# A change to a kernel

A Trainium2 kernel in raw Bass. Each change is traced through the code before it is run; then its result is given, and at the end why.

## The inputs

From the reference program:

~~~python
D_MODEL = 1024
BATCH = 1
SEQ = 256
DEPTH = 2
CHUNK = 64
Q_BLOCK = 128
N_A_LAYERS = DEPTH // 2
N_B_LAYERS = DEPTH - N_A_LAYERS
CONV_WIDTH = 31
N_HEADS = 8
QK_NOPE_DIM = 128
QK_ROPE_DIM = 64
QK_DIM = QK_NOPE_DIM + QK_ROPE_DIM
V_HEAD_DIM = 128
KV_LORA_RANK = D_MODEL // 4
Q_LORA_RANK = 3 * KV_LORA_RANK // 2
ROPE_THETA = 10000.0
SOFTMAX_SCALE = QK_DIM ** -0.5
N_GROUPS = 4
EXPERTS_PER_GROUP = 8
N_EXPERTS = N_GROUPS * EXPERTS_PER_GROUP
TOP_K_IN_GROUP = 2
D_EXPERT = D_MODEL // 2
EPS = 1e-6
MASK_VALUE = -1e30
kernel_name = "conv_mla_yoco_hier_moe_block"
_drawn_inputs = setup_inputs
def setup_inputs(seed: int = 0) -> dict:
    key = jax.random.key(seed)
    ks = iter(jax.random.split(key, 40))
    def nrm(shape, scale):
        return jax.random.normal(next(ks), shape, jnp.float32) * scale
    def gain(shape):
        return 1.0 + nrm(shape, 0.05)
    D, NA, NB, L = D_MODEL, N_A_LAYERS, N_B_LAYERS, DEPTH
    x = nrm((BATCH, SEQ, D), 1.0)
    offsets = jax.random.randint(next(ks), (BATCH, 1), 0, 64) * CHUNK
    positions = (jnp.arange(SEQ, dtype=jnp.int32)[None, :] + offsets).astype(jnp.int32)
    return {
        "x": x,
        "positions": positions,
        "a_norm_g": gain((NA, D)),
        "a_pw1_w": nrm((NA, D, 2 * D), D ** -0.5),
        "a_pw1_b": nrm((NA, 2 * D), 0.01),
        "a_dw_w": nrm((NA, CONV_WIDTH, D), CONV_WIDTH ** -0.5),
        "a_dw_b": nrm((NA, D), 0.01),
        "a_ln_g": gain((NA, D)),
        "a_ln_b": nrm((NA, D), 0.01),
        "a_pw2_w": nrm((NA, D, D), D ** -0.5),
        "a_pw2_b": nrm((NA, D), 0.01),
        "kv_norm_g": gain((D,)),
        "w_dkv": nrm((D, KV_LORA_RANK), D ** -0.5),
        "kv_latent_g": gain((KV_LORA_RANK,)),
        "w_kr": nrm((D, QK_ROPE_DIM), D ** -0.5),
        "w_ukv": nrm((KV_LORA_RANK, N_HEADS * (QK_NOPE_DIM + V_HEAD_DIM)), KV_LORA_RANK ** -0.5),
        "k_norm_g": gain((QK_DIM,)),
        "b_norm_g": gain((NB, D)),
        "w_dq": nrm((NB, D, Q_LORA_RANK), D ** -0.5),
        "q_latent_g": gain((NB, Q_LORA_RANK)),
        "w_uq": nrm((NB, Q_LORA_RANK, N_HEADS * QK_DIM), Q_LORA_RANK ** -0.5),
        "q_norm_g": gain((NB, QK_DIM)),
        "w_o": nrm((NB, N_HEADS * V_HEAD_DIM, D), (N_HEADS * V_HEAD_DIM) ** -0.5),
        "ffn_norm_g": gain((L, D)),
        "w_group": nrm((L, D, N_GROUPS), D ** -0.5),
        "b_group": nrm((L, N_GROUPS), 0.01),
        "w_router": nrm((L, D, N_EXPERTS), D ** -0.5),
        "b_router": nrm((L, N_EXPERTS), 0.01),
        "w_gate_up": nrm((L, N_EXPERTS, D, 2 * D_EXPERT), D ** -0.5),
        "w_down": nrm((L, N_EXPERTS, D_EXPERT, D), D_EXPERT ** -0.5),
    }
def setup_inputs(seed=0):
    import zlib
    import numpy as np
    out = dict(_drawn_inputs(seed))
    spreads = {}
    factors = {'a_pw1_b': 4.057,
     'a_ln_b': 4.956,
     'a_pw2_b': 2.751,
     'kv_latent_g': 2.836,
     'k_norm_g': 4.324,
     'b_norm_g': 3.982,
     'q_latent_g': 3.818,
     'q_norm_g': 3.104,
     'b_group': 3.074,
     'b_router': 3.521}
    for name, (base, spread) in spreads.items():
        noise = np.random.default_rng([zlib.crc32(name.encode()), seed]).standard_normal(out[name].shape)
        drawn = base * np.exp(spread * noise) if base else spread * noise
        out[name] = jnp.asarray(drawn.astype(out[name].dtype))
    for name, factor in factors.items():
        out[name] = (out[name] * factor).astype(out[name].dtype)
    return out
~~~

## The kernel

This version passes the check below. Parts that the changes do not touch are left out, as marked.

~~~python
from contextlib import ExitStack
import numpy as np
import concourse.bass as bass
from concourse import mybir
ALU = mybir.AluOpType
ACT = mybir.ActivationFunctionType
F32 = mybir.dt.float32
F32R = mybir.dt.float32r
I32 = mybir.dt.int32
AX_X = mybir.AxisListType.X
P = 128
EPS = 1e-6
# ... lines 13 to 20 left out
def trunk_kernel(nc: bass.Bass, a, out):
    _, S, D = a["x"].shape
    L, NE, _, FF2 = a["w_gate_up"].shape
    F = FF2 // 2
    TT = S // P
    KD = D // P
    KF = F // P
    CW = a["a_dw_w"].shape[1]
    PAD = CW - 1
# ... lines 30 to 37 left out
    EG = NE // GROUPS
    NR = GROUPS + NE
    PASSES = -(-S // CAP)
    QUADS = NE // SIDE
    ROUNDS = QUADS * (PASSES - 1) + 1
    HALF = 512
    assert TT == 2 and D == 2 * HALF and NOPE == P and DV == P and QUAD == P and KF * P == F and NE == 32
    with ExitStack() as ctx:
        def sb(name, shape, dt=F32):
            return ctx.enter_context(nc.sbuf_tensor(name, shape, dt))
        def sem(name):
            return ctx.enter_context(nc.semaphore(name))
        bank = [ctx.enter_context(nc.psum_tensor(f"bank{i}", [P, HALF], F32)) for i in range(8)]
# ... lines 51 to 69 left out
        NC_ = PASSES * NE + SIDE
        ident = sb("ident", [P, P])
        upto = sb("upto", [P, P])
        ones = sb("ones", [P, P])
        eps_c = sb("eps_c", [P, 1])
        warm = sb("warm", [P, 1])
        ang = sb("ang", [P, TT, HR])
        cols = sb("cols", [P, P])
        dwT = sb("dwT", [P, KD, CW])
        iota_i = sb("iota_i", [P, CAP], I32)
        iota = sb("iota", [P, CAP])
# ... lines 81 to 86 stand in the diff
        inv_freq = sb("inv_freq", [P, HR])
        pos_i = sb("pos_i", [P, TT], I32)
        pos_f = sb("pos_f", [P, TT])
        cos = sb("cos", [P, TT, HR])
        sin = sb("sin", [P, TT, HR])
        ss = sb("ss", [P, 4])
        rms = sb("rms", [P, 4])
# ... lines 94 to 102 left out
        em = sb("em", [P, TT, NE])
        eeq = sb("eeq", [P, TT, NE])
        oh1 = sb("oh1", [P, TT, NE])
        oh2 = sb("oh2", [P, TT, NE])
# ... lines 107 to 111 left out
        picked = sb("picked", [P, TT, NE])
        slot = sb("slot", [P, TT, NC_])
        cmx = sb("cmx", [P, 1 + PASSES])
        rounds_i = sb("rounds_i", [P, 1], I32)
# ... lines 116 to 153 left out
        diag = spot(2 * UNIT, CW, P)
        dw_rows = spot(moe0, D)
        pw2_b_row = spot(moe0 + D, D)
        rows_a = spot(moe0 + 2 * D, P)
# ... lines 158 to 163 left out
        block_of_buffered = [b for b in range(len(SUMS)) for _ in range(CW - SUMS[b][3] - 2)]
# ... lines 165 to 195 left out
        early_rows, late_rows = [], []
        for loads, at, parts in (
            (early_rows, 0, (("a_norm_g", a["a_norm_g"][0], KD), ("pw1_b", a["a_pw1_b"][0], 2 * KD), ("dw_b", a["a_dw_b"][0], KD))),
            (late_rows, 4 * KD, (
                ("ln_g", a["a_ln_g"][0], KD), ("ln_b", a["a_ln_b"][0], KD), ("kv_norm_g", a["kv_norm_g"], KD),
                ("b_norm_g", a["b_norm_g"][0], KD), ("ffn_norm_g0", a["ffn_norm_g"][0], KD), ("ffn_norm_g1", a["ffn_norm_g"][1], KD),
                ("kv_latent_g", a["kv_latent_g"], RKV // P), ("q_latent_g", a["q_latent_g"][0], RQ // P),
                ("k_gn", a["k_norm_g"][0:NOPE], 1), ("q_gn", a["q_norm_g"][0][0:NOPE], 1),
                ("ffn_norm_p0", a["ffn_norm_g"][0], KD), ("ffn_norm_p1", a["ffn_norm_g"][1], KD))),
        ):
            first = at
            for name, ap, n in parts:
                spots[name] = at
                if name.startswith("ffn_norm_p"):
                    for half in range(2):
                        loads.append((at - first + 4 * half, 4, ap[half * HALF:(half + 1) * HALF].rearrange("(p k) -> k p", k=4)))
                else:
                    loads.append((at - first, n, ap.rearrange("(k p) -> k p", p=P)))
                at += n
        N_EARLY, N_ROWS = 4 * KD, at
# ... lines 216 to 222 stand in the diff
        def slot_of(l, g):
            return slot_order[l][g % SLOTS]
        def slot_last(l, u):
            return slot_order[l][turn_last[u]]
        def landed_last(u, i):
            before = sum(1 for g in range(EARLY) if g % SLOTS == turn_last[u])
# ... lines 229 to 232 left out
        def col(name, k=0, n=1):
            return cols[:, spots[name] + k:spots[name] + k + n]
        def over(ap, n):
            return ap.unsqueeze(2).to_broadcast([P, ap.shape[1], n])
        def sc_junk(i, n):
            return arena[:, 9216 + i * HALF:9216 + i * HALF + n]
# ... lines 239 to 246 left out
        def wo_bank(j):
            return (6, 7, 2, 3)[j]
        def prob_block(n):
            if n < 2:
                return pT0[:, 4 * n:4 * n + 4, :]
            return pT1[:, 2 * (n - 2):2 * (n - 2) + 2, :, :].rearrange("p h k q -> p (h k) q")
# ... lines 253 to 258 stand in the diff
        cols_tr, cols_ready = sem("cols_tr"), sem("cols_ready")
        dve_step = sem("dve_step")
        rn_ready = sem("rn_ready")
        ssq, rms_ready, xn_ready, tr_done, xT_ready = sem("ssq"), sem("rms_ready"), sem("xn_ready"), sem("tr_done"), sem("xT_ready")
        h_ready = {i: sem(f"h_ready{i}") for i in (1, 3)}
        xT2_ready = sem("xT2_ready")
        pw1_done, sg_ready, u_ready, u_zero = sem("pw1_done"), sem("sg_ready"), sem("u_ready"), sem("u_zero")
        mean_set = sem("mean_set")
        tap_done, diag_ready, pe_conv_done = sem("tap_done"), sem("diag_ready"), sem("pe_conv_done")
        product_ready, pool_added, conv_dve, conv_act = sem("product_ready"), sem("pool_added"), sem("conv_dve"), sem("conv_act")
        mean_done, diff_ready = sem("mean_done"), sem("diff_ready")
        sq_ready, var_done, lstd_ready, dn_ready = sem("sq_ready"), sem("var_done"), sem("lstd_ready"), sem("dn_ready")
        c_ready, pw2_done, hb_ready = sem("c_ready"), sem("pw2_done"), sem("hb_ready")
        logits_done = sem("logits_done")
        gexp_in, gexp_ready, eexp_in, eexp_ready = sem("gexp_in"), sem("gexp_ready"), sem("eexp_in"), sem("eexp_ready")
        mask_ready, pos_done, rounds_ready = sem("mask_ready"), sem("pos_done"), sem("rounds_ready")
        count_done = sem("count_done")
        E = []
        for l in range(L):
            e = {n: sem(f"{n}_{l}") for n in (
                "gate_done", "used", "half_done", "pick_ready", "pw_ready", "g_done", "xs_ready", "silu_done", "hid_ready",
                "hT_done", "hidT_ready", "back_done", "pwT_ready", "y_ready", "s_done", "s_added")}
            e["unit_in"] = [sem(f"unit_in{i}_{l}") for i in range(SLOTS)]
            E.append(e)
        w_c, w_uq, w_ukv, w_o = sem("w_c"), sem("w_uq"), sem("w_ukv"), sem("w_o")
        ang_ready, trig = sem("ang_ready"), sem("trig")
        c_done, csq, crms_ready, cn_ready = sem("c_done"), sem("csq"), sem("crms_ready"), sem("cn_ready")
        ctr_done, cT_ready = sem("ctr_done"), sem("cT_ready")
        kvmm_done, kv_evac, qmm_done, q_evac = sem("kvmm_done"), sem("kv_evac"), sem("qmm_done"), sem("q_evac")
        kr_ready = sem("kr_ready")
        kss_ready, krms_ready, k_ready = sem("kss_ready"), sem("krms_ready"), sem("k_ready")
        qss_ready, qrms_ready, q_ready = sem("qss_ready"), sem("qrms_ready"), sem("q_ready")
        hd_tr, hd_dve, hd_act = sem("hd_tr"), sem("hd_dve"), sem("hd_act")
        sc_done, smax_ready, exp_done, p_ready = sem("sc_done"), sem("smax_ready"), sem("exp_done"), sem("p_ready")
        ptr_done, pT_dve, pT_act = sem("ptr_done"), sem("pT_dve"), sem("pT_act")
        o_done, o_dve, o_act, wo_done = sem("o_done"), sem("o_dve"), sem("o_act"), sem("wo_done")
        out_done = sem("out_done")
        block = ctx.enter_context(nc.Block())
        @block.sync
        def _(sp):
            x_t = a["x"][0].rearrange("(t p) d -> p t d", p=P)
            for t in range(TT):
                sp.dma_start(h[:, t, :], x_t[:, t, :]).then_inc(x_in[t], 16)
            pw1 = a["a_pw1_w"][0].rearrange("(k p) c -> p k c", p=P)
            def pw1_in(i):
                c0 = (i % 2) * D + (i // 2) * 2 * P
                sp.dma_start(pw1_sb[i], pw1[:, :, c0:c0 + 2 * P]).then_inc(w_pw1[i], 16)
            pw1_in(0)
            pw1_in(1)
            sp.dma_start(pw2_b_row, a["a_pw2_b"].to_broadcast([P, D])).then_inc(small_in, 16)
            sp.dma_start(inv_freq[:, :], a["inv_freq"].to_broadcast([P, HR])).then_inc(pos_in, 16)
            sp.dma_start(pos_i[:, :], a["positions"][0].rearrange("(t p) -> p t", p=P), allow_slow_non_contiguous=True).then_inc(pos_in, 16)
            for i in range(2, KD):
                pw1_in(i)
            for r, n, ap in late_rows:
                sp.dma_start(rows_b[r:r + n, :], ap, allow_slow_non_contiguous=True).then_inc(late_in, 16)
            for i in range(2):
                sp.dma_start(pw2_sb[i], a["a_pw2_w"][0].rearrange("(k p) c -> p k c", p=P)[:, :, i * HALF:(i + 1) * HALF]
                             ).then_inc(w_pw2[i], 16)
            for l in range(L):
                sp.dma_start(wr[:, l, :, 0:GROUPS], a["w_group"][l].rearrange("(k p) g -> p k g", p=P)).then_inc(small2_in, 16)
                sp.dma_start(wr[:, l, :, GROUPS:NR], a["w_router"][l].rearrange("(k p) g -> p k g", p=P)).then_inc(small2_in, 16)
                sp.dma_start(br[:, l, 0:GROUPS], a["b_group"][l:l + 1].to_broadcast([P, GROUPS])).then_inc(small2_in, 16)
                sp.dma_start(br[:, l, GROUPS:NR], a["b_router"][l:l + 1].to_broadcast([P, NE])).then_inc(small2_in, 16)
            sp.dma_start(qk_gr[:, 0, :], a["k_norm_g"][NOPE:QK].unsqueeze(0).to_broadcast([P, ROPE])).then_inc(small2_in, 16)
            sp.dma_start(qk_gr[:, 1, :], a["q_norm_g"][0:1, NOPE:QK].to_broadcast([P, ROPE])).then_inc(small2_in, 16)
            def unit_dma(l, slot, u, ex, blocks):
                src = a["w_gate_up"][l] if u < GU else a["w_down"][l]
                if blocks:
                    r0 = (u // SIDE) * HALF if u < GU else 0
                    src = src[bass.ds(ex + u % SIDE, 1), r0:r0 + HALF, :].rearrange("e (p k) c -> (e p) k c", k=4)
# ... lines 330 to 332 left out
                sp.dma_start(unit_sb[slot], src).then_inc(E[l]["unit_in"][slot], 16)
            def unit_free(e, n, u, blocks):
                sp.wait_ge(e["used"], UNITS * n + ((u // SIDE + 1) * SIDE if blocks else u + 1))
            def experts(l, first):
                e = E[l]
                for g in range(EARLY):
                    if g < SLOTS:
                        first(g)
# ... lines 341 to 343 left out
                sp.wait_ge(rounds_ready, l + 1)
                n_last = sp.value_load(rounds_i[0:1, 0:1], min_val=1, max_val=ROUNDS)
                with sp.Fori(0, n_last) as i:
# ... lines 347 to 352 left out
                return n_last
            def first_after_conv(g):
                if 1 <= g < 5:
                    sp.wait_ge(pw1_done, 2 * g)
                if g == 5:
                    sp.wait_ge(mean_done, 1)
                    sp.wait_ge(ang_ready, 1)
                if g == 7:
                    sp.wait_ge(pw2_done, 3)
                if g == 8:
                    sp.wait_ge(pw2_done, 4)
            last = experts(0, first_after_conv) + (QUADS - 2)
            unit_free(E[0], last, 6, True)
            sp.dma_start(w_dq_sb, a["w_dq"][0].rearrange("(k p) c -> p k c", p=P)).then_inc(w_c, 16)
            sp.dma_start(w_dkvr_sb[:, :, 0:RKV], a["w_dkv"].rearrange("(k p) c -> p k c", p=P)).then_inc(w_c, 16)
            sp.dma_start(w_dkvr_sb[:, :, RKV:RKV + ROPE], a["w_kr"].rearrange("(k p) c -> p k c", p=P)).then_inc(w_c, 16)
            sp.dma_start(w_uq_sb, a["w_uq"][0].rearrange("(k p) c -> p k c", p=P)).then_inc(w_uq, 16)
            unit_free(E[0], last, UNITS - 1, True)
            sp.dma_start(w_ukv_sb, a["w_ukv"].rearrange("(k p) c -> p k c", p=P)).then_inc(w_ukv, 16)
            sp.dma_start(w_o_sb, a["w_o"][0].rearrange("(k p) c -> p k c", p=P)).then_inc(w_o, 16)
            def first_after_attention(g):
                if g == 0:
                    sp.wait_ge(c_done, 4)
                if g == 1:
                    sp.wait_ge(qmm_done, 6)
# ... lines 378 to 383 stand in the diff
            for j in range(4):
                tt, hf = j // 2, j % 2
                sp.wait_ge(E[1]["s_added"], 4 * last + (j + 1))
                sp.dma_start(out_t[:, tt, hf * HALF:(hf + 1) * HALF], h[:, tt, hf * HALF:(hf + 1) * HALF]).then_inc(out_done, 16)
            sp.wait_ge(out_done, 64)
        @block.gpsimd
        def _(pool):
            nc.gpsimd.memset(ident[:, :], 0.0).then_inc(zeroed, 1)
# ... lines 392 to 394 left out
            nc.gpsimd.affine_select(out=ident[:, :], in_=ident[:, :], compare_op=ALU.not_equal, fill=1.0, base=0,
# ... lines 396 to 399 left out
            nc.gpsimd.memset(ones[:, :], 1.0).then_inc(const_ready, 1)
            nc.gpsimd.memset(eps_c[:, :], EPS).then_inc(const_ready, 1)
# ... lines 402 to 411 left out
            for b, (m, acc, other, w0) in enumerate(SUMS):
                for i in range(CW - w0):
# ... lines 414 to 419 left out
                        nc.gpsimd.tensor_tensor(dst, dst, product_buf(j % PRODUCTS), ALU.add).then_inc(pool_added, 1)
                        j += 1
                pool.wait_ge(pool_added, sums_done(b) - 1)
                nc.gpsimd.tensor_tensor(acc, acc, other, ALU.add).then_inc(pool_added, 1)
        @block.scalar
        def _(act):
# ... lines 426 to 432 stand in the diff
                act.wait_ge(x_in[t], 16)
                nc.scalar.activation(xn[:, t, :], h[:, t, :], ACT.Square, accum_out=ss[:, t:t + 1]).then_inc(a_ssq, 1)
                act.wait_ge(a_ssq, t + 1)
                nc.scalar.activation(rms[:, t:t + 1], ss[:, t:t + 1], ACT.Sqrt, scale=1.0 / D, bias=eps_c[:, :]).then_inc(a_rms, 1)
            def norm(i, added, base=0):
                for t in range(TT):
                    act.wait_ge(added, base + (2 * t + 2))
                    nc.scalar.activation(xn[:, t, :], h[:, t, :], ACT.Square,
# ... lines 441 to 447 stand in the diff
                b = 0
                while p >= CW - SUMS[b][3]:
                    p, b = p - (CW - SUMS[b][3]), b + 1
                m, acc, other, w0 = SUMS[b]
                w = w0 + p
                if p == 0:
# ... lines 454 to 462 left out
                if w == 0:
                    nc.scalar.activation(dst, u_sb[:, m, w:w + S], ACT.Identity, scale=dwT[:, m, w:w + 1],
                                         bias=col("dw_b", m)).then_inc(product_ready, 1)
                else:
                    nc.scalar.activation(dst, u_sb[:, m, w:w + S], ACT.Copy, scale=dwT[:, m, w:w + 1]).then_inc(product_ready, 1)
            for m in range(KD):
# ... lines 469 to 471 left out
                nc.scalar.activation(sg[:, m % 2, :], bank[4 + m % 4][:, S:2 * S], ACT.Sigmoid,
                                     bias=col("pw1_b", KD + m)).then_inc(sg_ready, 1)
                if m == KD - 1:
                    nc.scalar.activation(warm[:, :], eps_c[:, :], ACT.Sqrt)
                for _ in range((0, 10, 10, 10, 10, 10, 10, CW)[m]):
                    if (p := next(made, None)) is not None:
                        product(p)
                for _ in range((8, 0, 6, 6, 6, 6, 0, 0)[m]):
                    if (i := next(diags, None)) is not None:
                        nc.scalar.activation(diag[:, i, :], ident[:, :], ACT.Copy, scale=dwT[:, ON_PE, i:i + 1]).then_inc(diag_ready, 1)
# ... lines 482 to 488 left out
            for t in range(TT):
                act.wait_ge(var_done, t + 1)
                nc.scalar.activation(std_t[:, t * P:(t + 1) * P], bank[t][:, 0:P], ACT.Sqrt, bias=eps_c[:, :]).then_inc(lstd_ready, 1)
# ... lines 492 to 495 left out
            nc.scalar.activation(warm[:, :], eps_c[:, :], ACT.Sqrt)
            def experts(l):
# ... lines 498 to 506 left out
                nc.scalar.activation(warm[:, :], eps_c[:, :], ACT.Silu)
                def quad(n):
                    act.wait_ge(e["gate_done"], n + 1)
                    nc.scalar.activation(sil, bank[0][:, :], ACT.Silu).then_inc(e["silu_done"], 1)
                    act.wait_ge(e["hT_done"], n + 1)
                    nc.scalar.copy(hidT, bank[0][:, :].rearrange("p (k c) -> p k c", k=KF)).then_inc(e["hidT_ready"], 1)
                    act.wait_ge(e["back_done"], n + 1)
                    nc.scalar.copy(pwT, bank[1][:, 0:S]).then_inc(e["pwT_ready"], 1)
                    for b in range(2):
                        if b == 0:
                            act.wait_ge(e["half_done"], n + 1)
# ... lines 518 to 531 stand in the diff
            last = experts(0)
            norm(2, E[0]["s_added"], 4 * last)
            for b in range(4):
                act.wait_ge(xT_ready, 8 + b + 1)
                t, kh = b // 2, b % 2
                for j in range(4):
                    k = 4 * kh + j
# ... lines 539 to 547 left out
            nc.scalar.activation(rms[:, 2:4], ss[:, 2:4], ACT.Sqrt, scale=1.0 / RQ, bias=eps_c[:, :]).then_inc(crms_ready, 1)
# ... lines 549 to 555 left out
            nc.scalar.activation(rms[:, 0:2], ss[:, 0:2], ACT.Sqrt, scale=1.0 / RKV, bias=eps_c[:, :]).then_inc(crms_ready, 1)
# ... lines 557 to 563 left out
            nc.scalar.activation(r_h[:, 1, :], ss_h[:, 1, :], ACT.Sqrt, scale=1.0 / QK, bias=eps_c[:, :]).then_inc(qrms_ready, 1)
# ... lines 565 to 586 left out
            for t in range(TT):
# ... lines 588 to 591 left out
                                         accum_out=ssum[:, t, hh:hh + 1]).then_inc(exp_done, 1)
                for n in ((1,), (3, 5))[t]:
                    act.wait_ge(ptr_done, n + 1)
                    nc.scalar.copy(prob_block(n), bank[prob_bank(n)][:, :].rearrange("p (a q) -> p a q", a=4)).then_inc(pT_act, 1)
                act.wait_ge(o_done, 2 * t + 2)
                nc.scalar.copy(oT[:, 4:8, t * P:(t + 1) * P], bank[1][:, :].rearrange("p (h q) -> p h q", h=4)).then_inc(o_act, 1)
            experts(1)
# ... lines 599 to 610 stand in the diff
                    k = 4 * kh + j
                    ins = nc.tensor.transpose(bank[b][:, j * P:(j + 1) * P], src[:, t, k * P:(k + 1) * P], ident[:, :])
                ins.then_inc(tr_done, 1)
            def norm(added, base=0):
                for b in range(4):
                    pe.wait_ge(added, base + (b + 1))
                    across(b, h)
# ... lines 618 to 624 stand in the diff
                    pe.wait_ge(u_ready, m - 3)
                for part in range(2):
                    if m % 2 == 0:
                        pe.wait_ge(w_pw1[m + part], 16)
                    for k in range(KD):
                        ins = nc.tensor.matmul(bank[4 + m % 4][:, part * S:(part + 1) * S],
                                               pw1_sb[2 * (m // 2) + part][:, k, (m % 2) * P:(m % 2 + 1) * P],
                                               xT[:, k, :], start=(k == 0), stop=(k == KD - 1))
                ins.then_inc(pw1_done, 1)
                if m == KD - 2:
                    pe.wait_ge(late_in, 16 * len(late_rows))
                    nc.tensor.transpose(bank[3][:, 0:N_ROWS - N_EARLY], rows_b[0:N_ROWS - N_EARLY, :],
                                        ident[0:N_ROWS - N_EARLY, 0:N_ROWS - N_EARLY]).then_inc(cols_tr, 1)
            pe.wait_ge(u_ready, ON_PE + 1)
            for w in range(CW):
                pe.wait_ge(diag_ready, w + 1)
                ins = nc.tensor.matmul(bank[2][:, 0:S], diag[:, w, :], u_sb[:, ON_PE, w:w + S], start=(w == 0), stop=(w == CW - 1))
            ins.then_inc(pe_conv_done, 1)
            pe.wait_ge(cols_ready, 2)
# ... lines 644 to 659 left out
                    ins = nc.tensor.matmul(bank[t][:, 0:P], mean_w, xT[:, m, t * P:(t + 1) * P], start=(m == 0), stop=(m == KD - 1))
                ins.then_inc(var_done, 1)
            pe.wait_ge(u_ready, KD)
            def pw2(t, hf):
                pe.wait_ge(w_pw2[hf], 16)
                for k in range(KD):
                    pe.wait_ge(c_ready, KD * t + k + 1)
# ... lines 667 to 672 stand in the diff
                                           start=(k == 0), stop=(k == KD - 1))
                ins.then_inc(logits_done, 1)
            pw2(0, 0)
            pw2(0, 1)
            pw2(1, 0)
            for b in range(2):
                pe.wait_ge(h_ready[1], b + 1)
                across(b, h)
            pw2(1, 1)
            pe.wait_ge(h_ready[1], 3)
# ... lines 683 to 701 stand in the diff
                        for t in range(TT):
                            ins = nc.tensor.matmul(bank[4 + k // 4][:, (k % 4) * QUAD:(k % 4 + 1) * QUAD],
                                                   xn_by_row[:, t, k // 4, k % 4, :] if blocks else xn[:, t, k * P:(k + 1) * P],
                                                   pick[:, t, :], start=(t == 0), stop=(t == TT - 1))
                        if k % 4 == 3:
                            ins.then_inc(e["g_done"], 1)
                def gate_up(landed, blocks):
                    for k in range(GU):
# ... lines 710 to 716 left out
                        for b in range(2):
                            for s in range(SIDE):
                                ins = nc.tensor.matmul(bank[b][s * CAP:(s + 1) * CAP, :], xs[:, k, s * CAP:(s + 1) * CAP],
                                                       rhs[s][:, b * HALF:(b + 1) * HALF], start=(k == 0), stop=(k == GU - 1))
# ... lines 721 to 726 left out
                def hidden_across(n, blocks):
                    pe.wait_ge(e["hid_ready"], n + 1)
                    for k in range(KF):
                        ins = nc.tensor.transpose(bank[0][:, k * QUAD:(k + 1) * QUAD], hid_by_row[:, k, :] if blocks else hid[:, k * P:(k + 1) * P],
                                                  ident[:, :])
                    ins.then_inc(e["hT_done"], 1)
                def weights_back(n):
                    pe.wait_ge(e["pw_ready"], n + 1)
                    for t in range(TT):
                        ins = nc.tensor.transpose(bank[1][:, t * P:(t + 1) * P], pw[:, t, :], ident[:, :])
                    ins.then_inc(e["back_done"], 1)
                def down(n, landed, blocks):
                    pe.wait_ge(e["hidT_ready"], n + 1)
                    for k in range(KF):
# ... lines 741 to 747 left out
                        for b in range(2):
                            for s in range(SIDE):
                                ins = nc.tensor.matmul(bank[2 + b][s * CAP:(s + 1) * CAP, :], hidT[:, k, s * CAP:(s + 1) * CAP],
                                                       rhs[s][:, b * HALF:(b + 1) * HALF], start=(k == 0), stop=(k == KF - 1))
# ... lines 752 to 757 left out
                def scatter(n, first):
                    pe.wait_ge(e["pwT_ready"], n + 1)
                    for j in range(4):
# ... lines 761 to 763 left out
                        if not (first and j < 2):
                            pe.wait_ge(e["s_added"], 4 * n + (j - 1))
                        nc.tensor.matmul(bank[6 + j % 2][:, :], pwT[:, t * P:(t + 1) * P], y_sb[:, hf * HALF:(hf + 1) * HALF],
# ... lines 767 to 771 left out
                    pe.wait_ge(e["unit_in"][slot_last(l, u)], landed_last(u, i))
                    return unit_sb[slot_last(l, u)]
                def quad(n, landed, first=False, end=False):
                    pe.wait_ge(e["xs_ready"], 2 * n + 2)
                    gate_up(landed, not first)
                    gather(n + 1, True)
# ... lines 778 to 790 stand in the diff
            last = experts(0)
            norm(E[0]["s_added"], 4 * last)
            pe.wait_ge(w_c, 48)
            def latents_across(src, t_banks, n):
                for k in range(n):
                    for t in range(TT):
                        ins = nc.tensor.transpose(bank[t_banks + k // 2][:, (2 * (k % 2) + t) * P:(2 * (k % 2) + t + 1) * P],
                                                  src[:, t, k * P:(k + 1) * P], ident[:, :])
# ... lines 799 to 817 left out
            for i in range(6):
# ... lines 819 to 824 left out
                for k in range(RQ // P):
                    ins = nc.tensor.matmul(bank[i % 4][:, :], cqT[:, k, t * P:(t + 1) * P],
                                           w_uq_sb[:, k, ch * HALF:(ch + 1) * HALF], start=(k == 0), stop=(k == RQ // P - 1))
# ... lines 828 to 830 left out
            for i in range(8):
# ... lines 832 to 834 left out
                for k in range(RKV // P):
                    ins = nc.tensor.matmul(bank[4 + i % 4][:, :], ckvT[:, k, t * P:(t + 1) * P],
                                           w_ukv_sb[:, k, ch * HALF:(ch + 1) * HALF], start=(k == 0), stop=(k == RKV // P - 1))
                ins.then_inc(kvmm_done, 1)
            pe.wait_ge(q_evac, 6)
            for n in range(16):
# ... lines 841 to 849 left out
                for j in range(4):
                    hh = 4 * hg + j
                    src = (q_h[:, t, hh, 0:NOPE], qrr[:, t, hh, :], k_tok[:, t, hh, :], krh[:, t, hh, :])[kind]
                    ins = nc.tensor.transpose(bank[n % 8][0:src.shape[1], j * P:(j + 1) * P], src, ident[:, :])
# ... lines 854 to 866 left out
            for t in range(TT):
                pe.wait_ge(p_ready, t + 1)
                for n in ((0, 1), (2, 3, 4, 5))[t]:
                    for j in range(4):
                        src = sc0[:, 4 * n + j, :] if n < 2 else sc1[:, 2 * (n - 2) + j // 2, (j % 2) * P:(j % 2 + 1) * P]
                        ins = nc.tensor.transpose(bank[prob_bank(n)][:, j * P:(j + 1) * P], src, ident[:, :])
# ... lines 873 to 875 left out
                for hh in range(H):
# ... lines 877 to 880 left out
                    if hh % 4 == 3:
                        ins.then_inc(o_done, 1)
# ... lines 883 to 886 left out
                for hf in range(2):
                    for hh in range(H):
                        ins = nc.tensor.matmul(bank[wo_bank(2 * t + hf)][:, :], oT[:, hh, t * P:(t + 1) * P],
                                               w_o_sb[:, hh, hf * HALF:(hf + 1) * HALF], start=(hh == 0), stop=(hh == H - 1))
                    ins.then_inc(wo_done, 1)
            norm(h_ready[3])
            for t in range(TT):
                pe.wait_ge(xT_ready, 12 + 2 * t + 2)
                logits(1, t)
            experts(1)
        @block.vector
        def _(dve):
            dve_n = [0]
            V = nc.vector
            def link(ins):
                dve_n[0] += 1
                ins.then_inc(dve_step, 1)
                dve.wait_ge(dve_step, dve_n[0])
            dve.wait_ge(const_ready, 7)
# ... lines 906 to 915 stand in the diff
                V.tensor_tensor(xT[:, 4 * kh:4 * kh + 4, t * P:(t + 1) * P], bank[b][:, :].rearrange("p (k q) -> p k q", k=4),
                                over(col(g, 4 * kh, 4), P), ALU.mult).then_inc(xT_ready, 1)
            def inverse_rms(i):
                dve.wait_ge(rms_ready, i)
                V.reciprocal(rn[:, :], rms[:, 0:2]).then_inc(rn_ready, 1)
            for t in range(TT):
                dve.wait_ge(a_rms, t + 1)
# ... lines 923 to 930 stand in the diff
            p2 = float(np.floor((TWO_PI - p1) * 2 ** 20) / 2 ** 20)
            p3 = float(np.float32(TWO_PI - p1 - p2))
            dve.wait_ge(pos_in, 32)
            link(V.tensor_copy(pos_f[:, :], pos_i[:, :]))
            for t in range(TT):
                ins = V.tensor_scalar(ang[:, t, :], inv_freq[:, :], pos_f[:, t:t + 1], None, ALU.mult)
# ... lines 937 to 955 left out
            for n, m in enumerate(ON_DVE + (SHARED,)):
                width = CW if m != SHARED else SPLIT
                chain = [bank[c][:, (n % 2) * S:(n % 2 + 1) * S] for c in range(2)]
                for w in range(width):
# ... lines 960 to 966 left out
                    if w == 0:
                        ins = V.tensor_scalar(acc, u_sb[:, m, 0:S], dwT[:, m, 0:1], col("dw_b", m), ALU.mult, ALU.add)
                    elif w == 1:
                        ins = V.tensor_scalar(acc, u_sb[:, m, 1:1 + S], dwT[:, m, 1:2], None, ALU.mult)
                    else:
                        dve.wait_ge(tap_done, last_tap[w % 2])
                        ins = V.scalar_tensor_tensor(out=cv[:, m, :] if w == (width - 1) // 2 * 2 else acc, in0=u_sb[:, m, w:w + S],
                                                     scalar=dwT[:, m, w:w + 1], in1=acc, op0=ALU.mult, op1=ALU.add)
# ... lines 975 to 978 left out
                if m == SHARED:
                    V.tensor_tensor(cv[:, m, :], cv[:, m, :], chain[1], ALU.add).then_inc(tap_done, 1)
                    taps += 1
                    dve.wait_ge(tap_done, taps)
                    dve.wait_ge(pool_added, sums_done(2))
                    V.tensor_tensor(cv[:, m, :], cv[:, m, :], side[2], ALU.add).then_inc(conv_dve, 1)
# ... lines 985 to 991 stand in the diff
                for g in range(2):
                    part = cv[:, 4 * g:4 * g + 4, t * P:(t + 1) * P]
                    V.tensor_tensor(part, part, bank[3][:, t * P:(t + 1) * P].unsqueeze(1).to_broadcast([P, 4, P]),
                                    ALU.subtract).then_inc(diff_ready, 1)
            for t in range(TT):
                dve.wait_ge(lstd_ready, t + 1)
# ... lines 998 to 1003 left out
            def add_conv(j):
                t, hf = j // 2, j % 2
                dve.wait_ge(pw2_done, j + 1)
                V.tensor_tensor(h[:, t, hf * HALF:(hf + 1) * HALF], bank[4 + j][:, :], h[:, t, hf * HALF:(hf + 1) * HALF],
# ... lines 1008 to 1015 left out
            def experts(l):
# ... lines 1017 to 1035 left out
                im = iota_m[:, 0:NE].unsqueeze(1).to_broadcast([P, TT, NE])
                for mx, oh in ((mx1, oh1), (mx2, oh2)):
                    link(V.tensor_reduce(mx[:, :], em[:, :, :], AX_X, ALU.max))
                    link(V.tensor_tensor(eeq[:, :, :], em[:, :, :], over(mx[:, :], NE), ALU.is_equal))
                    link(V.tensor_tensor(eeq[:, :, :], eeq[:, :, :], im, ALU.mult))
                    link(V.tensor_reduce(eix[:, :], eeq[:, :, :], AX_X, ALU.min))
                    link(V.tensor_tensor(oh[:, :, :], im, over(eix[:, :], NE), ALU.is_equal))
# ... lines 1043 to 1045 left out
                V.tensor_tensor(picked[:, :, :], oh1[:, :, :], oh2[:, :, :], ALU.add).then_inc(mask_ready, 1)
                V.tensor_tensor(w2[:, :], mx2[:, :], mx1[:, :], ALU.subtract).then_inc(eexp_in, 1)
                dve.wait_ge(pos_done, l + 1)
                link(V.tensor_tensor(eeq[:, :, :], bank[5][:, 0:TT * NE].rearrange("p (t x) -> p t x", t=TT), picked[:, :, :], ALU.mult))
                link(V.tensor_scalar(slot[:, :, 0:NE], eeq[:, :, :], -1.0, None, ALU.add))
# ... lines 1051 to 1054 left out
                def one_hot(n, first=False):
                    if not first:
# ... lines 1057 to 1062 left out
                def tokens_in(n, gain=f"ffn_norm_p{l}"):
                    for b in range(2):
                        dve.wait_ge(e["g_done"], 2 * n + (b + 1))
                        V.tensor_tensor(xs[:, 4 * b:4 * b + 4, :], bank[4 + b][:, :].rearrange("p (k c) -> p k c", k=4),
                                        over(col(gain, 4 * b, 4), QUAD), ALU.mult).then_inc(e["xs_ready"], 1)
                def hidden(n):
                    dve.wait_ge(e["silu_done"], n + 1)
                    dve.wait_ge(e["used"], UNITS * n + GU)
                    V.tensor_tensor(hid, sil, bank[1][:, :], ALU.mult).then_inc(e["hid_ready"], 1)
                def add_scattered(j, n, added):
                    t, hf = j // 2, j % 2
                    dve.wait_ge(e["s_done"], 4 * n + (j + 1))
# ... lines 1075 to 1086 stand in the diff
                dve.wait_ge(gexp_ready, l + 1)
                link(V.tensor_reduce(gsm[:, :], gex[:, :, :], AX_X, ALU.add))
                link(V.reciprocal(gw[:, :], gsm[:, :]))
                dve.wait_ge(eexp_ready, l + 1)
                link(V.tensor_scalar(w1[:, :], w2[:, :], 1.0, None, ALU.add))
                link(V.reciprocal(w1[:, :], w1[:, :]))
                link(V.tensor_tensor(w1[:, :], w1[:, :], gw[:, :], ALU.mult))
                link(V.tensor_tensor(w2[:, :], w1[:, :], w2[:, :], ALU.mult))
# ... lines 1095 to 1102 stand in the diff
                    gated(n, q)
                    one_hot(n + 1)
                    hidden(n)
                    tokens_in(n + 1)
                    for j in range(4):
# ... lines 1108 to 1113 stand in the diff
            for b in range(4):
                across(2, b, "b_norm_g")
            inverse_rms(2)
            dve.wait_ge(trig, 2)
            link(V.tensor_tensor(cos[:, :, :], cos[:, :, :], cos[:, :, :], ALU.mult))
            link(V.tensor_scalar(cos[:, :, :], cos[:, :, :], -2.0, 1.0, ALU.mult, ALU.add))
# ... lines 1120 to 1149 left out
            def q_out(i):
                t, ch = i // 3, i % 3
                dve.wait_ge(qmm_done, i + 1)
                V.tensor_copy(q_tok[:, t, ch * HALF:(ch + 1) * HALF], bank[i % 4][:, :]).then_inc(q_evac, 1)
# ... lines 1154 to 1186 left out
            def masked(n):
# ... lines 1188 to 1192 left out
                return V.scalar_tensor_tensor(out=dst, in0=bank[n][:, :].rearrange("p (h k) -> p h k", h=w), scalar=scale,
                                              in1=mk.unsqueeze(1).to_broadcast([P, w, HALF // w]), op0=ALU.mult, op1=ALU.add)
# ... lines 1195 to 1205 left out
            def heads_out(t):
                dve.wait_ge(o_done, 2 * t + 1)
                V.tensor_copy(oT[:, 0:4, t * P:(t + 1) * P], bank[0][:, :].rearrange("p (h q) -> p h q", h=4)).then_inc(o_dve, 1)
            def add_attention(t):
                for hf in range(2):
                    dve.wait_ge(wo_done, 2 * t + hf + 1)
                    V.tensor_tensor(h[:, t, hf * HALF:(hf + 1) * HALF], bank[wo_bank(2 * t + hf)][:, :],
                                    h[:, t, hf * HALF:(hf + 1) * HALF], ALU.add).then_inc(h_ready[3], 1)
# ... lines 1214 to 1232 left out
_INS = ["x", "positions", "a_norm_g", "a_pw1_w", "a_pw1_b", "a_dw_w", "a_dw_b", "a_ln_g", "a_ln_b", "a_pw2_w", "a_pw2_b",
        "kv_norm_g", "w_dkv", "kv_latent_g", "w_kr", "w_ukv", "k_norm_g", "b_norm_g", "w_dq", "q_latent_g", "w_uq",
        "q_norm_g", "w_o", "ffn_norm_g", "w_group", "b_group", "w_router", "b_router", "w_gate_up", "w_down"]
# ... lines 1236 to 1255 left out
~~~

## The check

Each version is built for the chip and then run in the instruction-level simulator with its race detector on. The run must end, and the outputs must be finite and agree with the reference within bounds. A version can fail by a data race, a semaphore race, a deadlock, NaN or inf, wrong values, a read of memory that it has not written, or a refusal by the build. The simulator fills memory that was never written with NaN and refuses most reads of bytes that still belong to an earlier tile.

## Change 1, to the kernel above

~~~diff
--- before.py
+++ after.py
@@ -81,6 +81,7 @@
         iota_m = sb("iota_m", [P, CAP])
         fills = sb("fills", [P, PASSES])
         wr = sb("wr", [P, L, KD, NR])
+        wr_flat = wr[:, :, :, :].rearrange("p l k r -> p (l k r)")
         br = sb("br", [P, L, NR])
         qk_gr = sb("qk_gr", [P, 2, ROPE])
         mask = sb("mask", [P, S])
@@ -216,7 +217,7 @@
         GU = KD
         UNITS = KD + KF
         EARLY = UNITS * (QUADS - 1)
-        slot_order = ((9, 0, 1, 2, 3, 6, 8, 4, 5, 7), (5, 4, 3, 2, 0, 1, 6, 7, 8, 9))
+        slot_order = ((9, 0, 1, 2, 3, 6, 8, 4, 5, 7), (5, 4, 3, 2, 6, 7, 8, 9, 0, 1))
         turn_last = [(EARLY % SLOTS + (u - 2)) % SLOTS for u in range(UNITS)]
         turn_last[0:2] = turn_last[6:8]
         assert EARLY % SLOTS == 4 and UNITS == SLOTS + 2
@@ -253,6 +254,7 @@
         x_in, w_pw1 = [sem(f"x_in{t}") for t in range(TT)], [sem(f"w_pw1_{i}") for i in range(KD)]
         w_pw2 = [sem(f"w_pw2_{i}") for i in range(2)]
         pos_in = sem("pos_in")
+        dw_in, dw_ready = sem("dw_in"), sem("dw_ready")
         rows_in, late_in, small_in, small2_in = sem("rows_in"), sem("late_in"), sem("small_in"), sem("small2_in")
         a_ssq, a_rms, a_rn = sem("a_ssq"), sem("a_rms"), sem("a_rn")
         zeroed, const_ready = sem("zeroed"), sem("const_ready")
@@ -378,6 +380,8 @@
                 if g == 3:
                     sp.wait_ge(kvmm_done, 8)
                 if g == 4:
+                    sp.wait_ge(o_done, 4)
+                if g == 8:
                     sp.wait_ge(wo_done, 4)
             last = experts(1, first_after_attention) + (QUADS - 2)
             out_t = out[0].rearrange("(t p) d -> p t d", p=P)
@@ -426,7 +430,7 @@
             for r, n, ap in early_rows:
                 act.dma_start(rows_a[r:r + n, :], ap).then_inc(rows_in, 16)
             for r, n in ((0, 16), (16, CW - 16)):
-                act.dma_start(dw_rows[r:r + n, :], a["a_dw_w"][0][r:r + n, :]).then_inc(rows_in, 16)
+                act.dma_start(dw_rows[r:r + n, :], a["a_dw_w"][0][r:r + n, :]).then_inc(dw_in, 16)
             act.wait_ge(const_ready, 7)
             nc.scalar.activation(warm[:, :], eps_c[:, :], ACT.Sqrt)
             for t in range(TT):
@@ -441,7 +445,8 @@
                                          accum_out=ss[:, t:t + 1]).then_inc(ssq, 1)
                 act.wait_ge(ssq, 2 * i)
                 nc.scalar.activation(rms[:, 0:2], ss[:, 0:2], ACT.Sqrt, scale=1.0 / D, bias=eps_c[:, :]).then_inc(rms_ready, 1)
-            act.wait_ge(cols_ready, 1)
+            nc.scalar.activation(warm[:, :], eps_c[:, :], ACT.Sigmoid)
+            act.wait_ge(dw_ready, 1)
             made, diags = iter(range(sum(CW - w0 for _, _, _, w0 in SUMS))), iter(range(CW))
             made_buffered = [0]
             def product(p):
@@ -518,14 +523,14 @@
                         else:
                             act.wait_ge(e["used"], UNITS * n + UNITS)
                         nc.scalar.copy(y_sb[:, b * HALF:(b + 1) * HALF], bank[2 + b][:, :]).then_inc(e["y_ready"], 1)
-                act.wait_ge(rounds_ready, l + 1)
-                n_last = act.value_load(rounds_i[0:1, 0:1], min_val=1, max_val=ROUNDS)
                 for n in range(QUADS - 1):
                     quad(n)
                     if l == 0 and n == 1:
                         act.wait_ge(ang_ready, 1)
                         nc.scalar.activation(sin[:, :, :], ang[:, :, :], ACT.Sin).then_inc(trig, 1)
                         nc.scalar.activation(cos[:, :, :], ang[:, :, :], ACT.Sin, scale=0.5).then_inc(trig, 1)
+                act.wait_ge(rounds_ready, l + 1)
+                n_last = act.value_load(rounds_i[0:1, 0:1], min_val=1, max_val=ROUNDS)
                 with act.Fori(0, n_last) as i:
                     quad(i + (QUADS - 1))
                 return n_last + (QUADS - 2)
@@ -599,12 +604,8 @@
         @block.tensor
         def _(pe):
             pe.wait_ge(const_ready, 7)
-            pe.wait_ge(rows_in, 16 * (len(early_rows) + 2))
-            nc.tensor.transpose(bank[7][:, 0:N_EARLY], rows_a[0:N_EARLY, :], ident[0:N_EARLY, 0:N_EARLY])
-            for m in range(KD):
-                ins = nc.tensor.transpose(bank[7][:, P + m * CW:P + (m + 1) * CW], dw_rows[0:CW, m * P:(m + 1) * P],
-                                          ident[0:CW, 0:CW])
-            ins.then_inc(cols_tr, 1)
+            pe.wait_ge(rows_in, 16 * len(early_rows))
+            nc.tensor.transpose(bank[7][:, 0:N_EARLY], rows_a[0:N_EARLY, :], ident[0:N_EARLY, 0:N_EARLY]).then_inc(cols_tr, 1)
             def across(b, src):
                 t, kh = b // 2, b % 2
                 for j in range(4):
@@ -618,7 +619,10 @@
             for b in range(4):
                 pe.wait_ge(xn_ready, b // 2 + 1)
                 across(b, xn)
-            pe.wait_ge(cols_ready, 1)
+            pe.wait_ge(dw_in, 32)
+            for m in range(KD):
+                ins = nc.tensor.transpose(bank[6][:, m * CW:(m + 1) * CW], dw_rows[0:CW, m * P:(m + 1) * P], ident[0:CW, 0:CW])
+            ins.then_inc(cols_tr, 1)
             pe.wait_ge(xT_ready, 4)
             for m in range(KD):
                 if m >= 4:
@@ -667,6 +671,9 @@
                     ins = nc.tensor.matmul(bank[4 + 2 * t + hf][:, :], cv[:, k, t * P:(t + 1) * P], pw2_sb[hf][:, k, :],
                                            start=(k == 0), stop=(k == KD - 1))
                 ins.then_inc(pw2_done, 1)
+            def keep_awake(n):
+                for _ in range(n):
+                    nc.tensor.matmul(bank[7][:, :], ident[:, :], wr_flat[:, 0:HALF], start=True, stop=True)
             def logits(l, t):
                 for k in range(KD):
                     ins = nc.tensor.matmul(bank[4][:, t * 64:t * 64 + NR], xT[:, k, t * P:(t + 1) * P], wr[:, l, k, :],
@@ -683,19 +690,19 @@
             across(2, h)
             pe.wait_ge(small2_in, 16 * (4 * L + 2))
             pe.wait_ge(xT_ready, 4 + 2)
-            logits(0, 0)
             pe.wait_ge(h_ready[1], 4)
             across(3, h)
+            logits(0, 0)
             pe.wait_ge(xT_ready, 4 + 4)
             logits(0, 1)
             def experts(l):
                 e = E[l]
+                keep_awake(3)
                 pe.wait_ge(mask_ready, l + 1)
                 nc.tensor.matmul(bank[5][:, 0:NE], upto[:, :], picked[:, 0, :], start=True, stop=True)
                 nc.tensor.matmul(bank[5][:, NE:2 * NE], ones[:, :], picked[:, 0, :], start=True, stop=False)
                 nc.tensor.matmul(bank[5][:, NE:2 * NE], upto[:, :], picked[:, 1, :], start=False, stop=True).then_inc(pos_done, 1)
-                nc.tensor.matmul(bank[6][:, 0:NE], ones[:, :], picked[:, 0, :], start=True, stop=False)
-                nc.tensor.matmul(bank[6][:, 0:NE], ones[:, :], picked[:, 1, :], start=False, stop=True).then_inc(count_done, 1)
+                keep_awake(1)
                 def gather(n, blocks):
                     pe.wait_ge(e["pick_ready"], n + 1)
                     for k in range(KD):
@@ -778,13 +785,16 @@
                     hidden_across(n, not first and not end)
                     weights_back(n)
                     down(n, landed, not first and not end)
+                    if first:
+                        pe.wait_ge(rounds_ready, l + 1)
                     scatter(n, first)
                 pe.wait_ge(xn_ready, 2 * l + 4)
                 gather(0, False)
-                pe.wait_ge(rounds_ready, l + 1)
-                n_last = pe.value_load(rounds_i[0:1, 0:1], min_val=1, max_val=ROUNDS)
+                nc.tensor.matmul(bank[6][:, 0:NE], ones[:, :], picked[:, 0, :], start=True, stop=False)
+                nc.tensor.matmul(bank[6][:, 0:NE], ones[:, :], picked[:, 1, :], start=False, stop=True).then_inc(count_done, 1)
                 for n in range(QUADS - 1):
                     quad(n, lambda u: unit_landed(UNITS * n + u), n == 0)
+                n_last = pe.value_load(rounds_i[0:1, 0:1], min_val=1, max_val=ROUNDS)
                 with pe.Fori(0, n_last) as i:
                     quad(i + (QUADS - 1), lambda u: last_landed(u, i), end=True)
                 return n_last + (QUADS - 2)
@@ -906,10 +916,6 @@
             link(V.tensor_copy(iota[:, :], iota_i[:, :]))
             V.tensor_scalar(iota_m[:, :], iota[:, :], -64.0, None, ALU.add)
             V.tensor_scalar(fills[:, :], iota[:, 0:PASSES], float(CAP), 0.5, ALU.mult, ALU.add)
-            dve.wait_ge(cols_tr, 1)
-            V.tensor_copy(cols[:, 0:N_EARLY], bank[7][:, 0:N_EARLY])
-            V.tensor_copy(dwT[:, :, :], bank[7][:, P:P + KD * CW].rearrange("p (m w) -> p m w", m=KD)).then_inc(cols_ready, 1)
-            dve.wait_ge(cols_ready, 1)
             def across(i, b, g):
                 t, kh = b // 2, b % 2
                 dve.wait_ge(tr_done, 4 * i + b + 1)
@@ -923,8 +929,15 @@
                 V.reciprocal(rn[:, t:t + 1], rms[:, t:t + 1]).then_inc(a_rn, 1)
                 dve.wait_ge(a_rn, t + 1)
                 V.tensor_scalar(xn[:, t, :], h[:, t, :], rn[:, t:t + 1], None, ALU.mult).then_inc(xn_ready, 1)
+                if t == 0:
+                    dve.wait_ge(cols_tr, 1)
+                    V.tensor_copy(cols[:, 0:N_EARLY], bank[7][:, 0:N_EARLY]).then_inc(cols_ready, 1)
+            dve.wait_ge(cols_ready, 1)
             for b in range(4):
                 across(0, b, "a_norm_g")
+            dve.wait_ge(cols_tr, 2)
+            V.tensor_copy(dwT[:, :, :], bank[6][:, 0:KD * CW].rearrange("p (m w) -> p m w", m=KD)).then_inc(dw_ready, 1)
+            dve.wait_ge(dw_ready, 1)
             MAGIC = 1.5 * 2.0 ** 23
             TWO_PI = 2.0 * np.pi
             p1 = float(np.float32(np.floor(TWO_PI * 2 ** 8) / 2 ** 8))
@@ -985,7 +998,7 @@
                 else:
                     V.tensor_tensor(cv[:, m, :], cv[:, m, :], chain[1], ALU.add).then_inc(conv_dve, 1)
                 if n == 3:
-                    dve.wait_ge(cols_tr, 2)
+                    dve.wait_ge(cols_tr, 3)
                     V.tensor_copy(cols[:, N_EARLY:N_ROWS], bank[3][:, 0:N_ROWS - N_EARLY]).then_inc(cols_ready, 1)
             dve.wait_ge(mean_done, 1)
             for t in range(TT):
@@ -1075,12 +1088,12 @@
                     V.tensor_tensor(h[:, t, hf * HALF:(hf + 1) * HALF], bank[6 + j % 2][:, :],
                                     h[:, t, hf * HALF:(hf + 1) * HALF], ALU.add).then_inc(added, 1)
                 one_hot(0, first=True)
+                tokens_in(0, f"ffn_norm_g{l}")
                 dve.wait_ge(count_done, l + 1)
                 link(V.tensor_reduce(cmx[:, 0:1], bank[6][:, 0:NE], AX_X, ALU.max))
                 link(V.tensor_scalar(cmx[:, 2:1 + PASSES], fills[:, 1:PASSES], cmx[:, 0:1], float(QUADS), ALU.is_le, ALU.mult))
                 link(V.tensor_reduce(cmx[:, 0:1], cmx[:, 2:1 + PASSES], AX_X, ALU.add))
                 V.tensor_scalar(rounds_i[:, :], cmx[:, 0:1], 1.0, None, ALU.add).then_inc(rounds_ready, 1)
-                tokens_in(0, f"ffn_norm_g{l}")
                 for q in range(1, PASSES):
                     ins = V.tensor_scalar(slot[:, :, q * NE:(q + 1) * NE], eeq[:, :, :], -1.0 - q * CAP, None, ALU.add)
                 link(ins)
@@ -1095,8 +1108,6 @@
                 link(V.tensor_tensor(oh1[:, :, :], oh1[:, :, :], over(w1[:, :], NE), ALU.mult))
                 link(V.tensor_tensor(oh2[:, :, :], oh2[:, :, :], over(w2[:, :], NE), ALU.mult))
                 link(V.tensor_tensor(oh1[:, :, :], oh1[:, :, :], oh2[:, :, :], ALU.add))
-                dve.wait_ge(rounds_ready, l + 1)
-                n_last = dve.value_load(rounds_i[0:1, 0:1], min_val=1, max_val=ROUNDS)
                 def quad(n, q, first=False):
                     if not first:
                         dve.wait_ge(e["back_done"], n)
@@ -1108,6 +1119,8 @@
                         add_scattered(j, n, e["s_added"])
                 for n in range(QUADS - 1):
                     quad(n, n, n == 0)
+                dve.wait_ge(rounds_ready, l + 1)
+                n_last = dve.value_load(rounds_i[0:1, 0:1], min_val=1, max_val=ROUNDS)
                 with dve.Fori(0, n_last) as i:
                     quad(i + (QUADS - 1), (i + (QUADS - 1)) % QUADS)
             experts(0)
~~~

### Trace

1. The hunks in the diff's order.
- `wr_flat`: a flat view of `wr`, 2·8·36 = 576 columns.
- `slot_order[1]`: slots 6 to 9 now come before 0 and 1.
- `dw_in`, `dw_ready`: new semaphores.
- SP: turn 4 waits for `o_done` 4, turn 8 for `wo_done` 4.
- ACT: the `dw_rows` loads count on `dw_in`; a Sigmoid into `warm` is added; the wait becomes `dw_ready` 1; the `rounds_i` load moves after the seven static quads.
- PE start: the row transpose stays in bank 7; the eight `dw_rows` transposes go to bank 6, later; the wait on `cols_ready` 1 is dropped.
- PE middle: `keep_awake` into bank 7; `logits(0, 0)` after `across(3, h)`; the count matmuls (bank 6) after `gather(0)`; the `rounds_ready` wait inside the first `quad`.
- DVE: the `cols` copy inside the t loop, the `dwT` copy after four `across`, `cols_tr` 3 for the late rows, `tokens_in(0)` before the count, the `rounds_i` load later.

2. `wr_flat[:, 0:HALF]`: 512 of 576 columns, inside the tensor. PE passes `pe.wait_ge(small2_in, 16 * (4 * L + 2))` before `experts(0)`, and that is 160 for 4·2 + 2 = 10 loads, so `wr` is written. Output [128, 512] fp32 fills one bank, legal for a matmul.

3. Is bank 7 free at `keep_awake(3)`? For l = 0 its last content is `pw2(1, 1)` (4 + 2 + 1 = 7), read by `add_conv(3)`; PE waits `h_ready[1]` 4 first. For l = 1 it is `wo_bank(1)` = 7, read by `add_attention`, and `norm(h_ready[3])` waits up to 4. Later writers of bank 7 are scatters on PE itself, with `start` given by unprinted lines. Closed by the `h_ready` waits.

4. Count matmuls in bank 6 after `gather(0, False)`. The DVE reader waits `count_done`, and `rounds_ready` rises only after the reduction chain. The next PE write to bank 6 is scatter j = 0, which skips the `s_added` wait on the first quad; the new `if first: pe.wait_ge(rounds_ready, l + 1)` stands just ahead of it. Could this deadlock? DVE does `one_hot(0)`, then `tokens_in(0)` waiting `g_done` 2, which `gather(0)` gives, then `count_done`, which follows the gather on PE. No cycle appears in that chain.

5. The moved `rounds_i` loads. ACT and DVE wait `rounds_ready` just before loading; PE waited it inside its first quad. SP is unchanged. The value is still read after its write, so all four loops get the same count.

6. `logits(0, 0)` after `across(3, h)`. Bank 4 was drained by `add_conv(0)`, covered by `h_ready[1]`; bank 3 is another bank. `xT_ready` 6 is still waited before. The `logits_done` increments still number two. DVE's wait on `logits_done` is in left-out lines, so a cycle there is not shown either way.

7. SP slots: turns 4 to 7 now load slots 6 to 9 after `o_done` 4, and slots 0 and 1 wait for `wo_done` 4 at turns 8 and 9, where they formerly waited at turn 4. What attention keeps in slots 6 to 9 is in unprinted allocation lines. `slot_of` and `slot_last` read the same tuple, so the `unit_in` counts follow the permutation.

8. Row loads: PE waits `16 * len(early_rows)` on `rows_in`, now the count of exactly those loads, and 32 on `dw_in` for two loads. `cols_tr` goes 1, 2, 3 from PE in order; DVE waits 1, 2, 3 at the matching copies. ACT's `dw_ready` 1 also covers `cols`, as DVE waited `cols_ready` 1 earlier. The added Sigmoid writes only `warm`, and ACT's earlier write of it stands ahead of the Square activations whose `a_ssq` ACT has waited for.

9. Bank 7 at the start: the DVE copy to `cols` ends before `dve.wait_ge(cols_ready, 1)`, which precedes `across(0, ...)` and hence all four `xT_ready` increments. PE waits `xT_ready` 4 before pw1, and m = 3 is the first trip into bank 7. Ordered, even without the dropped wait.

10. Bank 6 at the start: who orders the reuse? PE writes columns 0 to 247 with the eight transposes, then `pe.wait_ge(xT_ready, 4)`, then the m loop. Trip m = 0 uses bank 4, m = 1 bank 5, and m = 2 writes `bank[4 + m % 4]` = bank 6, columns 0:256 for part 0 with `start` at k = 0. DVE reads bank 6 in `V.tensor_copy(dwT[:, :, :], bank[6][:, 0:KD * CW]...)`, placed after the fourth `across`.

11. Which waits lie on PE before m = 2? `xT_ready` 4 is raised by DVE's fourth `across`, which precedes the `dwT` copy, so it does not show that the copy is over. `if m >= 4: pe.wait_ge(u_ready, m - 3)` does not act at m = 2. `w_pw1[2]` and `w_pw1[3]` come from SP loads that `pw1_in` issues with no wait on DVE. `dw_ready`, which would show the read done, is waited by ACT and DVE, not by PE in these lines; the hunk together with the following printed lines shows all of the path to m = 2.

12. Does a side path close it? At m = 4, `u_ready` 1 depends on ACT work behind `dw_ready`, but that is two trips too late: banks 6 and 7 are already rewritten. In the version before, the same kind of copy was covered by `pe.wait_ge(cols_ready, 1)`, the very line removed. In time, two trips of 16 fp32 matmuls lie between, so the copy would probably finish first and the values come out right; that is timing, not order. The Trainium skill's PSUM page states that a TensorE write and a VectorE read of one bank and quadrant at once collide, and asks for a semaphore guard by bank.

13. Weighing. The rounds and semaphore counts close on printed lines; bank 7, the slot order and the logits reader rest partly on unseen lines. The bank 6 write at m = 2 against the `dwT` read has no ordering on any path and exists on every run, so a race detector working from semaphore order should report it early. The forecast is a data race in bank 6.

Verdict before the run: it fails with a data race (chance of passing: 12 in 100).

### Result

The version failed with a data race.

~~~text
PsumBankConflict: PSUM bank conflict (core 0): PE WRITE(bank6) and the earlier DVE READ(bank6) both use PSUM bank 6, partitions 0-31, and nothing orders them: the earlier instruction is DVE instruction #13 and engine PE is only synchronized with DVE instructions through #12.
Prior Instruction I-4865 : DVE TensorCopy wait:S[cols_tr]>=2 out=[dt.float32@dwT_set:[[248, 128], [1, 248]]] in=[dt.float32@bank6_set:[[512, 128], [1, 248]]]  update:S[dw_ready]++1
Current Instruction I-1662 :  PE Matmult wait:S[w_pw1_2]>=16 out=[dt.float32@bank6_set:[[512, 128], [1, 256]]] in=[dt.float32@xT_set:[[2048, 128], [1, 256]], dt.float32@ring_set+4096:[[24576, 128], [1, 128]]] start_tensor_calc=True stop_tensor_calc=False tile_size=(128, 128) tile_position=(0, 0) 
~~~

## Trying a fix

Step 11 of the trace found this fault. The PE Matmult behind `w_pw1_2` is trip m = 2, and DVE instruction #13 is the `dwT` copy. PE has seen DVE only through #12, so it needs `dw_ready` 1 before trip m = 2.

~~~diff
--- before.py
+++ after.py
@@ -628,4 +628,6 @@
                 if m >= 4:
                     pe.wait_ge(u_ready, m - 3)
+                if m == 2:
+                    pe.wait_ge(dw_ready, 1)
                 for part in range(2):
                     if m % 2 == 0:
~~~

`dw_ready` rises only when the copy out of bank 6 is complete, so the m = 2 write is ordered after the read. No cycle arises: the copy needs `cols_tr` 2, which PE raises before the loop. No count or space changes. What remains is a fault hidden by the early stop, in the slot order, the moved logits or the later count matmuls, which rest partly on left-out lines; a pass is still the likelier outcome. Chance of passing: 87 in 100.

The patched version passed the check.

The run confirms that the added wait orders the bank 6 write after the copy, and the check finds no other fault behind it; the patched version was not run on a chip. The patch cures the fault and keeps every hunk. It gives up only the freedom of PE to start trip m = 2 while DVE still copies `dwT`. The same wait just ahead of the loop would also close it, holding back two more trips.

## Why change 1 failed

The rule that decides the case is that accesses by two engines to one PSUM bank and quadrant must be ordered; it is in the message and on the Trainium skill's PSUM page. Before the change both sets of transposes lay in bank 7, and the removed `pe.wait_ge(cols_ready, 1)` covered both copies.

That page says an actual overlap raises `PSUM_COLLISION` and spoils reads, so a chip is exposed; whether these two accesses would overlap there is not run.

The trace in hindsight. Steps 10 to 12 decided it and hold: they name the bank, both accesses, the insufficient `xT_ready` wait and the removed one. The patched version, which differs from the failing one by one wait, passed with the slot order (step 7) and the logits order (step 6) in place, both of which rested partly on left-out lines. The check thus accepts them together with the other hunks, though no run tested either alone.

To carry over. When a PSUM evacuation is moved to another bank and its old wait is dropped, find the first later write into that bank by another engine and check that it is ordered after the copy, directly or through other engines: by a wait on a semaphore raised by the evacuating copy or by something ordered after it. A semaphore raised by the instruction before the copy does not show that the copy is over.
